# A change to a kernel

A Trainium2 kernel in raw Bass. Each change is traced through the code before it is run; then its result is given, and at the end why.

## The inputs

From the reference program:

~~~python
D_MODEL = 1024
BATCH = 1
SEQ = 256
DEPTH = 1
N_MEM = 256
SC_WIDTH = D_MODEL
SC_KERNEL = 3
CF_WIDTH = D_MODEL
CF_KERNEL = 31
XA_HEADS = 4
XA_HEAD_DIM = D_MODEL // XA_HEADS
PEER_HEADS = 8
PEER_NKEYS = 128
PEER_TOPK = 16
PEER_QDIM = 256
PEER_HALF = PEER_QDIM // 2
PEER_EXPERTS = PEER_NKEYS * PEER_NKEYS
PEER_CHUNK = 128
IN_COLS = 3 * SC_WIDTH + 2 * CF_WIDTH + 2 * D_MODEL
EPS = 1e-6
N_HEADS_A = 8
N_KV_A = 2
HEAD_DIM_A = 64
WINDOW = 128
BLOCK = 128
N_HEADS_B = 8
QK_NOPE = 64
QK_ROPE = 32
V_DIM_B = 64
Q_LORA = 256
KV_LORA = 128
ROPE_THETA = 10000.0
D_FF = 4 * D_MODEL
WIDTH_A = N_HEADS_A * HEAD_DIM_A
WIDTH_B = N_HEADS_B * V_DIM_B
KV_WIDTH_A = N_KV_A * HEAD_DIM_A
Q_HEAD_B = QK_NOPE + QK_ROPE
KV_HEAD_B = QK_NOPE + V_DIM_B
SPLITS = (D_MODEL, D_MODEL, WIDTH_A, KV_WIDTH_A, KV_WIDTH_A, Q_LORA, KV_LORA, QK_ROPE)
D_IN = int(sum(SPLITS))
SPLIT_IDX = tuple(int(i) for i in np.cumsum(SPLITS)[:-1])
_drawn_inputs = setup_inputs
def setup_inputs(seed=0):
    out = dict(first_inputs(seed))
    for name, value in second_inputs(seed + 1).items():
        if name != "x":
            out[name + "_2"] = value
    return out
def setup_inputs(seed=0):
    import zlib
    import numpy as np
    out = dict(_drawn_inputs(seed))
    spreads = {}
    factors = {'cf_b_pw1': 2.769,
     'cf_ln_g': 2.745,
     'cf_ln_b': 2.704,
     'norm_xa_g': 5.932,
     'norm_mem_g': 4.809,
     'q_a_norm_2': 7.439,
     'kv_a_norm_2': 4.657,
     'post_norm_mix_2': 3.743,
     'pre_norm_mlp_2': 12.825,
     'post_norm_mlp_2': 16.539,
     'sinks_2': 5.993}
    for name, (base, spread) in spreads.items():
        noise = np.random.default_rng([zlib.crc32(name.encode()), seed]).standard_normal(out[name].shape)
        drawn = base * np.exp(spread * noise) if base else spread * noise
        out[name] = __import__('jax').numpy.asarray(drawn.astype(out[name].dtype))
    for name, factor in factors.items():
        out[name] = (out[name] * factor).astype(out[name].dtype)
    return out
~~~

## The kernel

This version passes the check below. Parts that the changes do not touch are left out, as marked.

~~~python
from contextlib import ExitStack
import concourse.bass as bass
from concourse import mybir
F32, F32R, BF16 = mybir.dt.float32, mybir.dt.float32r, mybir.dt.bfloat16
I32, U32 = mybir.dt.int32, mybir.dt.uint32
ALU = mybir.AluOpType
ACT = mybir.ActivationFunctionType
AX = mybir.AxisListType.X
P = 128
SEQ = 256
D = 1024
DT = D // P
NC = SEQ // P
EPS = 1e-6
SCK, CFK = 3, 31
XH, XHD = 4, 256
PH, NKEYS, TOPK = 8, 128, 16
HA, HDA, KVA = 8, 64, 2
HB, NOPE, ROPE = 8, 64, 32
QHB, KVHB = NOPE + ROPE, 128
FF = 4096
RING, SLOT = 3, 2048
LEAD = 2
PAIRS = PH // 2
SEEN = 3 * P
ROWS_EARLY, ROWS_LATE = 5, 11
GROUP = 4
DIAGS = 8
# ... lines 29 to 43 left out
VEC_AT, NVEC = {}, 0
for _name, _n in VECS:
    VEC_AT[_name] = NVEC
    NVEC += _n
CONSTS = [("ident", P), ("band", SEEN), ("causal", SEEN), ("rot", P), ("freq", 1), ("iota", TOPK)]
CONST_AT, NCONST = {}, 0
# ... lines 50 to 57 stand in the diff
    p, split = [], {}
    def add(weight, blocks, name, per, engine, first=0):
        for n, b in enumerate(blocks):
            p.append((weight, b, [(name, first + n * per + j) for j in range(per)], engine))
    def other(name, n, engine, first=0):
        p.append((None, 0, [(name, first + i) for i in range(n)], engine))
# ... lines 64 to 79 left out
    add("w_xo", range(4), "xo", 2, "dve")
    for pair in range(PAIRS):
        add("w_peer_q", [2 * pair, 2 * pair + 1], "pq", 2, "act", 4 * pair)
# ... lines 83 to 107 stand in the diff
            if t % 2 == 0:
                split[gate_tile(t + 1)] = "w_in_2", t // 2
                p.append(("w_in_2", t // 2, [gate_tile(t)], "act"))
# ... lines 111 to 115 left out
    for half in range(2):
# ... lines 117 to 119 left out
PLAN, SECOND_OF = plan()
LOADS = [(weight, b) for weight, b, _, _ in PLAN if weight]
LOAD_AT = {key: i for i, key in enumerate(LOADS)}
TILES = [(name, i, engine) for _, _, tiles, engine in PLAN for name, i in tiles]
TILE_AT = {(name, i): t for t, (name, i, _) in enumerate(TILES)}
LOAD_OF = {tile: LOAD_AT[weight, b] for weight, b, tiles, _ in PLAN if weight for tile in tiles}
LOAD_OF.update((tile, LOAD_AT[key]) for tile, key in SECOND_OF.items())
LAST_TILE = [max(TILE_AT[tile] for tile in LOAD_OF if LOAD_OF[tile] == i) for i in range(len(LOADS))]
# ... lines 128 to 132 left out
BEFORE_GATHERS = LOAD_OF["pq", 15]
DVE_BUSY = ([("w_in", b) for b in (*range(12), *range(20, 28))]
            + [("w_kv", b) for b in range(4, 8)] + [("cf_w_pw2", b) for b in range(2)]
# ... lines 136 to 144 stand in the diff
NORMS = [("mix", 8), ("mem", 8), ("ln_mean", 8), ("ln_var", 8), ("xa", 8), ("peer", 8), ("post_mix", 8), ("mlp", 8), ("post_mlp", 8)]
SQUARES = [(name, k) for name, k in NORMS if name != "ln_mean"]
ROOTS = [name for name, _ in NORMS if name != "ln_mean"]
NORM_AT = {name: i for i, (name, _) in enumerate(NORMS)}
NORMED = {}
_n = 0
for _name, _k in NORMS:
    if _name not in ("ln_mean", "xa", "mlp"):
        _n += _k
# ... lines 154 to 161 stand in the diff
_n = 0
for _name, (_k, _, _, _) in SPLITS.items():
    _n += _k
# ... lines 165 to 167 left out
    return sum(n for _, n in SQUARES[:ROOTS.index(name)]) + k + 1
def split_count(name, k):
    return SPLIT_ENDS[name] - SPLITS[name][0] + k + 1
UNITS = [("x", h) for h in range(XH)] + [("a", h) for h in range(HA)] + [("b", h) for h in range(HB)]
PV_TILES = {"a": "apv", "b": "bpv"}
U2 = NC * SEQ
def two_blocks(nc, T):
    ctx = ExitStack()
    with ctx:
        def sem(name):
            return ctx.enter_context(nc.semaphore(name))
        def sb(name, words, dt=F32):
            return ctx.enter_context(nc.sbuf_tensor(name, [P, words], dt))
        W = DT * SEQ
# ... lines 182 to 186 left out
        h_norm = sb("h_norm", W)
        squares = sb("squares", W)
        zeros = sb("zeros", P)
        mean_d = sb("mean_d", P)
        mean_q = sb("mean_q", P)
        mean_kv = sb("mean_kv", P)
        rstd = sb("rstd", SEQ)
        root_buf = sb("root_buf", SEQ)
        eps = sb("eps", 1)
# ... lines 196 to 206 left out
        probs_t = squares[:, 0:2 * U2]
# ... lines 208 to 214 left out
        def shared(*tensors):
            with ExitStack() as scope:
                return [scope.enter_context(nc.sbuf_tensor(name, [P, words], dt)) for name, words, dt in tensors]
        K2 = 2 * TOPK
        (rows_late,) = shared(("rows_late", ROWS_LATE * 2 * D, F32))
# ... lines 220 to 230 left out
        x_hi = [sb("x_hi_a", W, F32R), x_hi_b]
        x_lo = [sb("x_lo_a", W, F32R), x_lo_b]
# ... lines 233 to 248 left out
        def h_piece(c, k):
            return squares[:, c * D + k * P:c * D + (k + 1) * P]
        def h_tile(k):
            return squares[:].rearrange("p (c t s) -> p t c s", c=NC, t=DT)[:, k]
        def by_chunk(tile):
            return tile.rearrange("p (c s) -> p c s", c=NC)
        late_places = list(range(RING))
        for load in range(BEFORE_GATHERS - RING + 1, BEFORE_GATHERS + 1):
            late_places += [RING + load % RING, 2 * RING + load % RING]
        late_places += [3 * RING, 3 * RING + 1]
        def expert_rows(k):
            if k < ROWS_EARLY:
# ... lines 261 to 272 stand in the diff
        o_b = q_a
        (hid_hi, hid_lo, hid) = shared(("hid_hi", FH * SEQ, F32R), ("hid_lo", FH * SEQ, F32R), ("hid", 4 * SEQ, F32))
        x_hi.append(hid_hi)
        x_lo.append(hid_lo)
        psum = [ctx.enter_context(nc.psum_tensor(f"bank{i}", [P, 512], F32)) for i in range(8)]
        ACC = psum[0:4]
        STAT, SCORE, TRANS = psum[4], psum[5:7], (psum[7], psum[4])
        Y_ACC = [psum[5:7], (psum[4], psum[7])]
        H_STAT, X_STAT = psum[5], psum[6]
        TAP_ACC = psum[5:7]
        SHORT_ACC, RSTD_PS = psum[7][:, 0:SEQ], psum[7][:, SEQ:2 * SEQ]
        def v(name, i=0, n=1):
            at = VEC_AT[name] + i
            return vec[:, at:at + n]
        def k_of(name, lo=0, hi=None):
            at = CONST_AT[name]
# ... lines 289 to 291 left out
        def ct(buf, i, width=SEQ):
            return buf[:, i * width:(i + 1) * width]
# ... lines 294 to 299 stand in the diff
        x_lo_ready = sem("x_lo_ready")
        hid_ready = sem("hid_ready")
# ... lines 302 to 309 left out
        acc_ready = sem("acc_ready")
        acc_freed = {"act": sem("acc_freed_by_act"), "dve": sem("acc_freed_by_dve")}
# ... lines 312 to 317 left out
        dve_step = sem("dve_step")
        rope_arg = sem("rope_arg")
        rope_ready = sem("rope_ready")
# ... lines 321 to 331 left out
        pt_copied = sem("pt_copied")
# ... lines 333 to 343 left out
        rows_free = sem("rows_free")
# ... lines 345 to 351 left out
        x_stat = sem("x_stat")
        x_rooted = sem("x_rooted")
        h_ready = sem("h_ready")
        residual_scaled = sem("residual_scaled")
        lora_squared = sem("lora_squared")
        lora_normed = sem("lora_normed")
# ... lines 358 to 364 left out
        def wait_drained(eng, name, i):
            engine, n = FREE_ORDER[TILE_AT[name, i]]
            eng.wait_ge(acc_freed[engine], n)
        def wait_tile(eng, name, i):
            eng.wait_ge(acc_ready, TILE_AT[name, i] + 1)
# ... lines 370 to 381 stand in the diff
            sp.dma_start(x_res[:].rearrange("p (t s) -> p t s", t=DT),
# ... lines 383 to 392 stand in the diff
            sp.dma_start(const[:], T["consts"]).then_inc(const_landed, 16)
            sp.dma_start(mem_raw.rearrange("p (t s) -> p t s", t=DT),
                         T["mem_t"].rearrange("(t p) s -> p t s", p=P)).then_inc(mem_landed, 16)
            sp.dma_start(pos_i, T["positions_2"].to_broadcast([P, SEQ])).then_inc(pos_landed, 16)
            sp.dma_start(pos_ci[:], T["positions_col"]).then_inc(pos_landed, 16)
# ... lines 398 to 405 stand in the diff
                sp.wait_ge(residual_added, DT + tiles.stop)
                sp.dma_start(T["out_t"].rearrange("(t p) s -> p t s", p=P)[:, tiles],
                             x_res[:].rearrange("p (t s) -> p t s", t=DT)[:, tiles]).then_inc(out_stored, 16)
            sp.wait_ge(out_stored, 32)
        @block.gpsimd
        def _(pool):
            g = nc.gpsimd
            g.memset(mean_d[:], 1.0 / D).then_inc(filled, 1)
            g.memset(mean_q[:], 1.0 / 256).then_inc(filled, 1)
            g.memset(mean_kv[:], 1.0 / 128).then_inc(filled, 1)
# ... lines 416 to 418 left out
            g.memset(eps_squared[:], EPS * EPS).then_inc(filled, 1)
            g.memset(eps[:], EPS).then_inc(filled, 1)
# ... lines 421 to 427 stand in the diff
            def gathers(head, stage_at, first=False):
                if not first:
# ... lines 430 to 448 left out
            gathers(1, stages[1])
            with pool.Fori(1, NC * PAIRS) as p:
# ... lines 451 to 457 stand in the diff
                    pool.wait_ge(s_front, u - 1)
                g.tensor_scalar(seen(alibi, u), dist[:], -float(2.0 ** (-(h + 1.0) * 8.0 / HA)), None,
                                ALU.mult).then_inc(alibi_scaled, 1)
                pool.wait_ge(alibi_scaled, u - XH + 1)
                g.tensor_tensor(seen(alibi, u), seen(alibi, u), k_of("band"), ALU.add).then_inc(alibi_ready, 1)
            subtract_to(len(LOADS))
        @block.tensor
        def _(pe):
            tile = [0]
            def open_tile(name, i):
                t = tile[0]
                assert TILE_AT[name, i] == t, (name, i, t)
                if t >= 4:
                    engine, n = FREE_ORDER[t - 4]
                    pe.wait_ge(acc_freed[engine], n)
                tile[0] += 1
                return ACC[t % 4]
            def slot(name, b):
                i = LOAD_AT[name, b]
# ... lines 477 to 482 stand in the diff
                return ct(x_hi[pair], first + k)[:, cols], ct(x_lo[pair], first + k)[:, cols]
            def three(out, stationary, moving, first, last):
                (s_hi, s_lo), (m_hi, m_lo) = stationary, moving
                nc.tensor.matmul(out, s_hi, m_hi, start=first, stop=False)
                nc.tensor.matmul(out, s_hi, m_lo, start=False, stop=False)
                return nc.tensor.matmul(out, s_lo, m_hi, start=False, stop=last)
            def linear(name, which, wname, b, x, kt, cols, lo=0, rows=P, first_k=0, after=None):
                w = slot(wname, b)
                for j, i in enumerate(which):
                    out = open_tile(name, i)
                    for k in range(kt):
                        at = k * cols + lo + j * P
                        mm = three(out[0:rows, 0:SEQ], [half[:, at:at + rows] for half in w],
                                   halves(x, first_k + k), k == 0, k == kt - 1)
                    mm.then_inc(acc_ready, 1)
                    if after is not None:
                        after(i)
# ... lines 500 to 553 left out
            def scores(u):
# ... lines 555 to 564 left out
                for c in range(NC):
                    mm = nc.tensor.matmul(SCORE[u % 2][:, SEEN_BY[c]], q[:, c * P:(c + 1) * P], k[:, 0:(c + 1) * P],
                                          start=True, stop=True)
                mm.then_inc(s_ready, 1)
            def transpose_probs(u):
                pe.wait_ge(p_ready, u + 1)
                pe.wait_ge(pt_copied, u - 1)
                for n in range(3):
                    mm = nc.tensor.transpose(ct(TRANS[u % 2], n, P), ct(seen(probs, u), n, P), ident)
                mm.then_inc(pt_ready, 1)
# ... lines 575 to 581 stand in the diff
                    values, row, at, width = v_a, P, (h // 4) * HDA, HDA
                else:
                    r = slice(NOPE * (h % 2), NOPE * (h % 2) + NOPE)
                    values, row, at, width = v_b, D, h * KVHB + NOPE, NOPE
                nc.tensor.matmul(out[r, 0:SEQ], values[:, at:at + width], pt[:, 0:SEQ], start=True, stop=False)
                nc.tensor.matmul(out[r, P:SEQ], values[:, row + at:row + at + width], pt[:, SEQ:SEEN],
                                 start=False, stop=True).then_inc(acc_ready, 1)
# ... lines 589 to 681 left out
            def lora_stat(name, kt, ones, first):
                out = open_tile(name, 0)
                for k in range(kt):
                    pe.wait_ge(lora_squared, first + k + 1)
# ... lines 686 to 728 stand in the diff
                        wait_drained(pe, "qb", h)
                        nc.tensor.matmul(out[0:QHB, 0:SEQ], rot, ct(q_b, h)[NOPE:QHB, :],
# ... lines 731 to 746 stand in the diff
                    if i == 0:
                        wait_drained(pe, "qa", 0)
                    elif i == 2:
                        wait_drained(pe, "qa", 1)
                    elif i == 4:
                        wait_drained(pe, "qa", 3)
# ... lines 753 to 776 left out
        def _(act):
# ... lines 778 to 786 left out
            def split_hi(x, k, ready, src, **scale):
                _, pair, first, reader = SPLITS[x]
                if reader is not None and k == 0:
                    act.wait_ge(acc_ready, TILE_AT[reader] + 1)
                ready(k)
                s.activation(ct(x_hi[pair], first + k), src, ACT.Copy, **scale).then_inc(x_hi_ready, 1)
            def split_all(x, ready, src, at=0):
                for k in range(SPLITS[x][0]):
                    split_hi(x, k, ready, ct(src, at + k))
            n_hi = [0]
# ... lines 797 to 811 stand in the diff
            def drained_tile(name, of=lambda k: k):
                return lambda k: wait_drained(act, name, of(k))
# ... lines 814 to 822 left out
            def drain(name, i, out, func=ACT.Copy, width=SEQ, bias=None, rows=slice(0, P)):
                ahead(name, i)
                wait_tile(act, name, i)
                more = {} if bias is None else {"bias": bias}
                s.activation(out, acc(name, i, width)[rows, :], func, **more).then_inc(acc_freed["act"], 1)
# ... lines 828 to 843 left out
            def exponents(u):
                kind, h = UNITS[u]
                act.wait_ge(s_front, u + 1)
                for c in range(NC):
# ... lines 848 to 851 left out
                    if kind == "a":
                        s.activation(sink_e[:, at:at + 1], v("sinks_2", h), ACT.Exp,
                                     bias=neg_max[:, at:at + 1]).then_inc(s_sink, 1)
            def normalise(u):
                act.wait_ge(inverse_ready, u - XH + 1)
                for c in range(NC):
                    at = NC * (u % 2) + c
# ... lines 859 to 861 left out
            def copy_transposed(u):
                act.wait_ge(pt_ready, u + 1)
# ... lines 864 to 870 stand in the diff
            round_to(0)
            root("mix")
            split_all("h1", normed_tile("mix"), h_norm)
            round_to(1)
            for b in range(4):
                for i in range(2 * b, 2 * b + 2):
                    drain("g", i, ct(sig, i), ACT.Sigmoid, bias=v("cf_b_pw1", 8 + i))
# ... lines 878 to 932 left out
                square_tile("peer", i, drained_tile("xo"), x_res)
            root("peer")
            split_all("peer", normed_tile("peer"), h_norm)
# ... lines 936 to 948 left out
            def head(g_, side, groups=None):
                for q, (lo, hi) in enumerate(groups or [(at, at + GROUP) for at in range(0, TOPK, GROUP)]):
                    act.wait_ge(dotted, g_ * TOPK + hi)
                    s.activation(gel[:, lo:hi], pre[:, side * TOPK + lo:side * TOPK + hi], ACT.Gelu).then_inc(gelu_done, 1)
                    act.wait_ge(weight_ready, g_ * (TOPK // GROUP) + (q + 1))
                    for k in range(lo, hi):
# ... lines 955 to 963 stand in the diff
                    s.activation(squares[:, c * D + half * 512:c * D + (half + 1) * 512].rearrange("p (t s) -> p t s", t=4),
                                 x_half(c, half), ACT.Square).then_inc(x_squared, 1)
            def root_of_h(c):
                act.wait_ge(x_stat, 2 * c + 1)
                if c:
                    act.wait_ge(residual_scaled, DT)
                s.activation(pos_row[:, 0:P], H_STAT[:, 0:P], ACT.Sqrt, bias=eps_squared[:, 0:1]).then_inc(x_rooted, 1)
# ... lines 971 to 987 left out
            head(NC * PH - 2, 0)
            head(NC * PH - 1, 1, LAST_GROUPS)
# ... lines 990 to 1000 stand in the diff
                    ins = s.activation(ct(k_a, kv)[half * HDA:(half + 1) * HDA, :],
                                       acc("ka", 0)[kv * HDA:(kv + 1) * HDA, :], ACT.Copy)
                    if kv == KVA - 1 and half == 1:
# ... lines 1004 to 1059 stand in the diff
                if i < HA + HB:
                    exponents(u)
                if 1 <= i <= HA + HB:
# ... lines 1063 to 1066 left out
            split_all("ob", drained_tile("bpv", lambda k: 2 * k + 1), o_b)
            for name, gate in (("ga", gate_a), ("gb", gate_b)):
                wait_drained(act, name, DT - 1)
                for half in range(2):
                    at = ct(gate, half, 4 * SEQ)
# ... lines 1072 to 1099 left out
        def _(dve):
# ... lines 1101 to 1113 left out
            def split_lo(x, k, src, gain=None):
                _, pair, first, reader = SPLITS[x]
                if reader is not None and k == 0:
                    dve.wait_ge(acc_ready, TILE_AT[reader] + 1)
                dve.wait_ge(x_hi_ready, split_count(x, k))
                out, hi = ct(x_lo[pair], first + k), ct(x_hi[pair], first + k).bitcast(F32)
                if gain is None:
                    ins = w_.tensor_tensor(out, src, hi, ALU.subtract)
                else:
                    ins = w_.scalar_tensor_tensor(out=out, in0=src, scalar=v(gain, k), in1=hi,
                                                  op0=ALU.mult, op1=ALU.subtract)
                ins.then_inc(x_lo_ready, 1)
# ... lines 1126 to 1128 left out
            def norm_split(name, src, gain, dst, x):
                rstd_of(name)
                k = NORMS[NORM_AT[name]][1]
                for i in range(k + 1):
# ... lines 1133 to 1135 left out
                    if i:
                        split_lo(x, i - 1, ct(dst, i - 1))
            n_lo = [0]
# ... lines 1139 to 1148 stand in the diff
                return done(ins, acc_freed["dve"])
            dve.wait_ge(vec_landed, 16)
            subtract_to(0)
# ... lines 1152 to 1438 left out
            def products(g_, c, side, pieces=(), last=False):
# ... lines 1440 to 1444 left out
                for k in range(TOPK):
                    dve.wait_ge(rows_landed[k], g_ * 16 + 16)
# ... lines 1447 to 1449 left out
                                            accum_out=pre[:, side * TOPK + k:side * TOPK + k + 1]).then_inc(dotted, 1)
                    if last:
# ... lines 1452 to 1460 stand in the diff
                    if k >= GROUP and k % GROUP == 1:
                        weigh(k // GROUP - 1, k // GROUP * GROUP - GROUP, k // GROUP * GROUP)
# ... lines 1463 to 1480 left out
            def h_of(c, k):
                w_.scalar_tensor_tensor(out=h_piece(c, k), in0=x_piece(c, k), scalar=gain_h[:, k:k + 1],
                                        in1=rstd[:, 0:P], op0=ALU.mult, op1=ALU.mult).then_inc(h_ready, 1)
# ... lines 1484 to 1507 left out
            with dve.Fori(PAIRS + 2, NC * PAIRS - 1) as p:
                pair(p, 1)
# ... lines 1510 to 1563 stand in the diff
                elif i == 15:
# ... lines 1565 to 1570 stand in the diff
                u = XH + i
                if i < HA + HB:
# ... lines 1573 to 1582 left out
                wait_tile(dve, "oa", i)
                dve.wait_ge(gates_open, 1 + i // 4)
                freed(w_.tensor_tensor(ct(gate_a, i), acc("oa", i), ct(gate_a, i), ALU.mult))
# ... lines 1586 to 1588 left out
                wait_tile(dve, "ob", i)
                dve.wait_ge(gates_open, 3 + i // 4)
                dve.wait_ge(*freed(w_.tensor_tensor(ct(gate_b, i), acc("ob", i), ct(gate_b, i), ALU.mult)))
# ... lines 1592 to 1639 left out
def host_tiles(w, cols, rows=None):
    import numpy as np
    k, n = w.shape
    rows = rows or k
# ... lines 1644 to 1653 left out
    half = ROPE // 2
# ... lines 1655 to 1662 left out
def kernel(**inputs):
# ... lines 1664 to 1686 left out
    for name, cols, rows in (("w_in", 256, D), ("w_kv", 256, D), ("sc_w_out", 256, D), ("cf_w_pw2", 256, D),
                             ("w_mix_out", 256, D), ("w_q", 256, D), ("w_xo", 256, D), ("w_peer_q", 256, D),
                             ("w_o_a_2", 512, 512), ("w_o_b_2", 512, 512), ("w_out_2", 256, D), ("w_up_2", 256, D),
                             ("w_down_2", P, FH * P), ("w_q_b_2", HB * QHB, 2 * P), ("w_kv_b_2", HB * KVHB, P)):
        arrays[name] = host_tiles(one[name], cols, rows)
    whole = one["w_in_2"].shape[1] // 256 * 256
    arrays["w_in_2"] = host_tiles(one["w_in_2"][:, :whole], 256)
    arrays["w_in_2_tail"] = host_tiles(one["w_in_2"][:, whole:], one["w_in_2"].shape[1] - whole)
    nc = bacc.Bacc("TRN2", target_bir_lowering=False, num_devices=1)
    T = {name: nc.dram_tensor(name + "_dram", x.shape, mybir.dt.from_np(x.dtype), kind="ExternalInput").ap()
         for name, x in arrays.items()}
    T["out_t"] = nc.dram_tensor("out_dram", (D, SEQ), F32, kind="ExternalOutput").ap()
# ... lines 1699 to 1701 left out
~~~

## The check

Each version is built for the chip and then run in the instruction-level simulator with its race detector on. The run must end, and the outputs must be finite and agree with the reference within bounds. A version can fail by a data race, a semaphore race, a deadlock, NaN or inf, wrong values, a read of memory that it has not written, or a refusal by the build. The simulator fills memory that was never written with NaN and refuses most reads of bytes that still belong to an earlier tile.

## Change 1, to the kernel above

~~~diff
--- before.py
+++ after.py
@@ -50,8 +50,8 @@
 for _name, _n in CONSTS:
     CONST_AT[_name] = NCONST
     NCONST += _n
-ROTATED = {6: 0, 7: 2, 8: 4, 9: 6}
-GATE_TILES = {4: (0, 1), 16: (12, 13), 17: (14,), 18: (15,), **{i: (i - 4,) for i in range(6, 16)}}
+ROTATED = {5: 0, 6: 2, 7: 4, 8: 6}
+GATE_TILES = {16: (11, 12), 17: (13, 14), 18: (15,), **{i: (i - 5,) for i in range(5, 16)}}
 def gate_tile(t):
     return ("ga", "gb")[t // DT], t % DT
 def plan():
@@ -83,25 +83,28 @@
         other("score", NC, "act", NC * pair)
         if pair == 0:
             other("htok", 4, "act")
+    p.append(("w_in_2_tail", 0, [("ckv", 0), ("kr", 0)], "act"))
+    add("w_in_2", [11], "cq", 2, "act")
+    other("kv_square", 1, "act")
     p.append(("w_in_2", 10, [("ka", 0), ("va", 0), ("va", 1)], "act"))
+    other("q_square", 1, "act")
     add("w_in_2", [8], "qa", 2, "act")
+    split["vb", 3] = "w_kv_b_2", 0
+    split["qb", HB - 1] = "w_q_b_2", 0
     for i in range(HA + HB + 3):
         if i >= 3:
             other(("apv", "bpv")[(i - 3) // HA], 1, "dve", (i - 3) % HA)
         if i == 0:
-            p.append(("w_in_2_tail", 0, [("ckv", 0), ("kr", 0)], "act"))
+            add("w_in_2", [9], "qa", 2, "act", 2)
         elif i == 1:
-            add("w_in_2", [9], "qa", 2, "act", 2)
+            p.append(("w_kv_b_2", 0, [("kn", h) for h in range(HB)], "act"))
         elif i == 2:
-            other("kv_square", 1, "act")
-            add("w_in_2", [11], "cq", 2, "act")
+            other("vb", 4, "act")
         elif i == 3:
-            p.append(("w_kv_b_2", 0, [("kn", h) for h in range(HB)] + [("vb", n) for n in range(4)], "act"))
+            other("krot", 1, "dve")
+            p.append(("w_q_b_2", 0, [("qb", h) for h in range(HB // 2)], "act"))
         elif i == 4:
-            other("q_square", 1, "act")
-            other("krot", 1, "dve")
-        elif i == 5:
-            p.append(("w_q_b_2", 0, [("qb", h) for h in range(HB)], "act"))
+            other("qb", HB // 2, "act", HB // 2)
         elif i in ROTATED:
             other("qrot", 2, "dve", ROTATED[i])
         for t in GATE_TILES.get(i, ()):
@@ -136,9 +139,25 @@
             + [("w_peer_q", b) for b in range(2, 6)]
             )
 BY_DVE = range(LOAD_OF["pq", 12], LOAD_OF["gb", 7])
-LO_BY = []
+WHOLE = range(BEFORE_GATHERS + 1, LOAD_OF["gb", 7] + 1)
+SLOTS = 9
+WHOLE_SLOT = dict(zip(WHOLE, [*range(SLOTS), 0, 1, 2, 7, 8, 6]))
+OCCUPANT, WHOLE_USE = {}, {}
+for _n, _i in enumerate(WHOLE):
+    _at = WHOLE_SLOT[_i]
+    WHOLE_USE[_i] = 1 + sum(WHOLE_SLOT[_j] == _at for _j in WHOLE[:_n])
+    OCCUPANT[_at] = _i
+def slots_of(i):
+    first = (i - (BEFORE_GATHERS - RING + 1)) % RING
+    return i % RING, RING + 2 * first, RING + 2 * first + 1
+LO_BY, HI_COUNT, RAW_COUNT = [], [], []
 _seen = {"dve": 0, "pool": 0}
 for _i in range(len(LOADS)):
+    HI_COUNT.append(_i + 1 - sum(_j <= _i for _j in WHOLE))
+    RAW_COUNT.append(sum(_j % RING == _i % RING and _j not in WHOLE for _j in range(_i + 1)))
+    if _i in WHOLE:
+        LO_BY.append(None)
+        continue
     _e = "pool" if _i % 3 == 2 and _i not in BY_DVE or LOADS[_i] in DVE_BUSY else "dve"
     _seen[_e] += 1
     LO_BY.append((_e, _seen[_e]))
@@ -154,8 +173,7 @@
         NORMED[_name] = _n
 SPLITS = {"h1": (8, 0, 0, None), "mem": (8, 1, 0, None), "sc": (8, 0, 0, ("gcf", 7)), "pw": (8, 1, 0, ("k", 7)),
           "merge": (8, 0, 0, ("sc", 7)), "xa": (8, 1, 0, ("pw", 7)), "o": (8, 0, 0, ("mix", 7)),
-          "peer": (8, 1, 0, ("q", 7)), "h2": (8, 0, 0, ("xo", 7)), "kv": (1, 1, 0, ("pq", 15)),
-          "q": (2, 1, 1, ("pq", 15)), "oa": (4, 1, 0, ("qb", 7)), "ob": (4, 1, 4, ("qb", 7)),
+          "peer": (8, 1, 0, ("q", 7)), "oa": (4, 1, 0, ("qb", 7)), "ob": (4, 1, 4, ("qb", 7)),
           "wo": (8, 0, 0, ("gb", 7)), "mlp": (8, 1, 0, ("ob", 7)), "hid0": (FH, 2, 0, None),
           "hid1": (FH, 2, 0, ("down", 7))}
 SPLIT_ENDS = {}
@@ -261,12 +279,12 @@
                 return rows_early[:, k * 2 * D:(k + 1) * 2 * D]
             at = late_places[k - ROWS_EARLY]
             return rows_late[:, at * 2 * D:(at + 1) * 2 * D]
-        (gate_a, gate_b, q_a, k_a, v_a, c_q, c_kv, k_r, q_b, k_b, v_b, o_a) = shared(
+        (gate_a, gate_b, q_a, k_a, v_a, c_q, c_kv, k_r, q_b, k_b, v_b, o_a, alibi) = shared(
             ("gate_a", W, F32), ("gate_b", W, F32), ("q_a", 4 * SEQ, F32), ("k_a", KVA * SEQ, F32),
             ("v_a", NC * P, F32), ("c_q", 2 * SEQ, F32), ("c_kv", SEQ, F32), ("k_r", SEQ, F32),
-            ("q_b", HB * SEQ, F32), ("k_b", HB * SEQ, F32), ("v_b", NC * D, F32), ("o_a", 4 * SEQ, F32))
-        alibi = squares[:, 2 * U2:]
-        lora_squares = h_norm
+            ("q_b", HB * SEQ, F32), ("k_b", HB * SEQ, F32), ("v_b", NC * D, F32), ("o_a", 4 * SEQ, F32),
+            ("alibi", 2 * U2, F32))
+        lora_squares, seen_t = h_norm[:, 0:2 * U2], h_norm[:, 2 * U2:]
         def seen(buf, u):
             return buf[:, (u % 2) * U2:(u % 2) * U2 + SEEN]
         SEEN_BY = (slice(0, P), slice(P, SEEN))
@@ -294,6 +312,7 @@
         def acc(name, i, width=SEQ):
             return ACC[TILE_AT[name, i] % 4][:, 0:width]
         raw_landed = [sem(f"raw_landed{i}") for i in range(RING)]
+        whole_landed = [sem(f"whole_landed{i}") for i in range(SLOTS)]
         w_hi_ready = sem("w_hi_ready")
         w_lo_ready = {"dve": sem("w_lo_by_dve"), "pool": sem("w_lo_by_pool")}
         x_hi_ready = sem("x_hi_ready")
@@ -370,12 +389,19 @@
         def ring(buf, i):
             words = T[LOADS[i][0]].shape[2]
             return buf[:, (i % RING) * SLOT:(i % RING) * SLOT + words]
+        def wait_halves_free(eng, i):
+            if i >= RING and i - RING not in WHOLE:
+                eng.wait_ge(acc_ready, LAST_TILE[i - RING] + 1)
+            elif i - RING in WHOLE:
+                eng.wait_ge(acc_ready, max(LAST_TILE[OCCUPANT[at]] for at in slots_of(i)[1:]) + 1)
         def w_lo_split(eng, api, i):
-            eng.wait_ge(w_hi_ready, i + 1)
-            if i >= RING:
-                eng.wait_ge(acc_ready, LAST_TILE[i - RING] + 1)
+            eng.wait_ge(w_hi_ready, HI_COUNT[i])
+            wait_halves_free(eng, i)
             api.tensor_tensor(ring(w_lo, i), ring(raw, i), ring(w_hi, i).bitcast(F32),
                               ALU.subtract).then_inc(w_lo_ready[LO_BY[i][0]], 1)
+        def whole(i):
+            at = late_places[WHOLE_SLOT[i]] * 2 * D
+            return rows_late[:, at:at + T[LOADS[i][0]].shape[2]]
         block = ctx.enter_context(nc.Block())
         @block.sync
         def _(sp):
@@ -383,10 +409,20 @@
                          T["x_t"].rearrange("(t p) s -> p t s", p=P)).then_inc(x_landed, 16)
             def load(i):
                 name, b = LOADS[i]
-                if i >= RING:
+                if i >= RING and i - RING not in WHOLE:
                     engine, n = LO_BY[i - RING]
                     sp.wait_ge(w_lo_ready[engine], n)
+                elif i - RING in WHOLE:
+                    sp.wait_ge(acc_ready, LAST_TILE[OCCUPANT[i % RING]] + 1)
                 sp.dma_start(ring(raw, i), T[name][b]).then_inc(raw_landed[i % RING], 16)
+            def load_whole(i):
+                name, b = LOADS[i]
+                n, at = i - WHOLE[0], WHOLE_SLOT[i]
+                if n < SLOTS:
+                    sp.wait_ge(rows_free, NC * PH * TOPK - TOPK + DIAGS + ROWS_EARLY + max(n + 1, RING))
+                else:
+                    sp.wait_ge(acc_ready, LAST_TILE[WHOLE[at]] + 1)
+                sp.dma_start(whole(i), T[name][b]).then_inc(whole_landed[at], 16)
             sp.dma_start(vec[:], T["vecs"]).then_inc(vec_landed, 16)
             load(0)
             load(1)
@@ -398,8 +434,9 @@
             sp.dma_start(subkeys[:].rearrange("p (a n) -> p a n", a=2), T["subkeys_t"].rearrange("a c n -> c a n")).then_inc(subkeys_landed, 16)
             for i in range(2, BEFORE_GATHERS + 1):
                 load(i)
-            sp.wait_ge(rows_free, NC * PH * TOPK - TOPK + DIAGS + ROWS_EARLY + RING)
-            for i in range(BEFORE_GATHERS + 1, len(LOADS)):
+            for i in WHOLE:
+                load_whole(i)
+            for i in range(WHOLE.stop, len(LOADS)):
                 load(i)
             for half in range(2):
                 tiles = slice(half * DT // 2, (half + 1) * DT // 2)
@@ -421,7 +458,7 @@
             n_lo = [0]
             def subtract_to(last):
                 while n_lo[0] <= min(last, len(LOADS) - 1):
-                    if LO_BY[n_lo[0]][0] == "pool":
+                    if n_lo[0] not in WHOLE and LO_BY[n_lo[0]][0] == "pool":
                         w_lo_split(pool, g, n_lo[0])
                     n_lo[0] += 1
             subtract_to(BEFORE_GATHERS)
@@ -451,7 +488,6 @@
                 pool.wait_ge(experts_known, p + 1)
                 gathers(p * 2, stages[0])
                 gathers(p * 2 + 1, stages[1])
-            pool.wait_ge(x_lo_ready, split_count("h2", DT - 1))
             for u in range(XH, XH + HA):
                 _, h = UNITS[u]
                 if u >= XH + 2:
@@ -477,6 +513,20 @@
                 engine, n = LO_BY[i]
                 pe.wait_ge(w_lo_ready[engine], n)
                 return ring(w_hi, i), ring(w_lo, i)
+            def whole_slot(name, b):
+                i = LOAD_AT[name, b]
+                pe.wait_ge(whole_landed[WHOLE_SLOT[i]], 16 * WHOLE_USE[i])
+                return whole(i)
+            def linear_whole(name, which, wname, b, cols, lo=0, rows=P):
+                w = whole_slot(wname, b)
+                for j, i in enumerate(which):
+                    out = open_tile(name, i)
+                    for k in range(DT):
+                        at = k * cols + lo + j * P
+                        pe.wait_ge(h_ready, DT + k + 1)
+                        mm = nc.tensor.matmul(by_chunk(out[0:rows, 0:SEQ]), w[:, at:at + rows], h_tile(k),
+                                              start=(k == 0), stop=(k == DT - 1))
+                    mm.then_inc(acc_ready, 1)
             def halves(x, k, cols=slice(0, SEQ)):
                 _, pair, first, _ = SPLITS[x]
                 pe.wait_ge(x_lo_ready, split_count(x, k))
@@ -575,7 +625,7 @@
             def sum_values(u):
                 kind, h = UNITS[u]
                 pe.wait_ge(pt_copied, u + 1)
-                pt = seen(probs_t, u)
+                pt = seen(seen_t, u)
                 out = open_tile(PV_TILES[kind], h)
                 if kind == "a":
                     r = slice(HDA * (h % 2), HDA * (h % 2) + HDA)
@@ -686,43 +736,44 @@
                     mm = nc.tensor.matmul(out[:, 0:SEQ], ones[:], ct(lora_squares, first + k),
                                           start=(k == 0), stop=(k == kt - 1))
                 mm.then_inc(acc_ready, 1)
-            def latent_keys_values():
-                w = slot("w_kv_b_2", 0)
+            def latent_keys():
+                w = whole_slot("w_kv_b_2", 0)
+                pe.wait_ge(lora_normed, 1)
                 for h in range(HB):
                     out = open_tile("kn", h)
-                    three(out[0:NOPE, 0:SEQ], [half[:, h * KVHB:h * KVHB + NOPE] for half in w], halves("kv", 0),
-                          True, True).then_inc(acc_ready, 1)
+                    nc.tensor.matmul(out[0:NOPE, 0:SEQ], w[:, h * KVHB:h * KVHB + NOPE], c_kv[:],
+                                     start=True, stop=True).then_inc(acc_ready, 1)
+            def latent_values():
+                w = whole_slot("w_kv_b_2", 0)
                 for c in range(NC):
                     for part in range(2):
                         out = open_tile("vb", 2 * c + part)
-                        three(out[:, :], halves("kv", 0, slice(c * P, (c + 1) * P)),
-                              [half[:, part * 512:(part + 1) * 512] for half in w], True, True).then_inc(acc_ready, 1)
-            def latent_queries():
-                w = slot("w_q_b_2", 0)
-                for h in range(HB):
+                        nc.tensor.matmul(out[:, :], c_kv[:, c * P:(c + 1) * P], w[:, part * 512:(part + 1) * 512],
+                                         start=True, stop=True).then_inc(acc_ready, 1)
+            def latent_queries(heads):
+                w = whole_slot("w_q_b_2", 0)
+                for h in heads:
                     out = open_tile("qb", h)
                     for k in range(2):
+                        pe.wait_ge(lora_normed, 2 + k)
                         at = k * HB * QHB + h * QHB
-                        mm = three(out[0:QHB, 0:SEQ], [half[:, at:at + QHB] for half in w], halves("q", k), k == 0, k == 1)
+                        mm = nc.tensor.matmul(out[0:QHB, 0:SEQ], w[:, at:at + QHB], ct(c_q, k),
+                                              start=(k == 0), stop=(k == 1))
                     mm.then_inc(acc_ready, 1)
             def beside_attention(i):
                 if i == 0:
-                    linear("ckv", range(1), "w_in_2_tail", 0, "h2", DT, P + ROPE)
-                    linear("kr", range(1), "w_in_2_tail", 0, "h2", DT, P + ROPE, lo=P, rows=ROPE)
+                    linear_whole("qa", range(2, 4), "w_in_2", 9, 256)
                 elif i == 1:
-                    linear("qa", range(2, 4), "w_in_2", 9, "h2", DT, 256)
+                    latent_keys()
                 elif i == 2:
-                    lora_stat("kv_square", 1, mean_kv, 0)
-                    linear("cq", range(2), "w_in_2", 11, "h2", DT, 256)
+                    latent_values()
                 elif i == 3:
-                    latent_keys_values()
-                elif i == 4:
-                    lora_stat("q_square", 2, mean_q, 1)
                     wait_drained(pe, "kr", 0)
                     out = open_tile("krot", 0)
                     nc.tensor.matmul(out[0:QHB, 0:SEQ], rot, k_r[NOPE:QHB, :], start=True, stop=True).then_inc(acc_ready, 1)
-                elif i == 5:
-                    latent_queries()
+                    latent_queries(range(HB // 2))
+                elif i == 4:
+                    latent_queries(range(HB // 2, HB))
                 elif i in ROTATED:
                     for h in (ROTATED[i], ROTATED[i] + 1):
                         out = open_tile("qrot", h)
@@ -731,16 +782,21 @@
                                          start=True, stop=True).then_inc(acc_ready, 1)
                 for t in GATE_TILES.get(i, ()):
                     name, n = gate_tile(t)
-                    linear(name, [n], "w_in_2", t // 2, "h2", DT, 256, lo=(t % 2) * P)
-            linear("ka", range(1), "w_in_2", 10, "h2", DT, 256)
-            w = slot("w_in_2", 10)
+                    linear_whole(name, [n], "w_in_2", t // 2, 256, lo=(t % 2) * P)
+            linear_whole("ckv", range(1), "w_in_2_tail", 0, P + ROPE)
+            linear_whole("kr", range(1), "w_in_2_tail", 0, P + ROPE, lo=P, rows=ROPE)
+            linear_whole("cq", range(2), "w_in_2", 11, 256)
+            lora_stat("kv_square", 1, mean_kv, 0)
+            linear_whole("ka", range(1), "w_in_2", 10, 256)
+            w = whole_slot("w_in_2", 10)
             for c in range(NC):
                 out = open_tile("va", c)
                 for k in range(DT):
-                    mm = three(out[:, 0:P], halves("h2", k, slice(c * P, (c + 1) * P)),
-                               [half[:, k * 256 + P:(k + 1) * 256] for half in w], k == 0, k == DT - 1)
+                    mm = nc.tensor.matmul(out[:, 0:P], h_piece(c, k), w[:, k * 256 + P:(k + 1) * 256],
+                                          start=(k == 0), stop=(k == DT - 1))
                 mm.then_inc(acc_ready, 1)
-            linear("qa", range(2), "w_in_2", 8, "h2", DT, 256)
+            lora_stat("q_square", 2, mean_q, 1)
+            linear_whole("qa", range(2), "w_in_2", 8, 256)
             for i in range(HA + HB + 3):
                 u = XH + i
                 if i < HA + HB:
@@ -797,15 +853,17 @@
             def ahead(name, i):
                 if (name, i) in LOAD_OF:
                     at = LOAD_OF[name, i]
-                    round_to(min(at + LEAD, BEFORE_GATHERS) if at <= BEFORE_GATHERS else at + LEAD)
+                    if at not in WHOLE:
+                        round_to(min(at + LEAD, BEFORE_GATHERS) if at <= BEFORE_GATHERS else at + LEAD)
             def round_to(last):
                 while n_hi[0] <= min(last, len(LOADS) - 1):
                     i = n_hi[0]
-                    act.wait_ge(raw_landed[i % RING], 16 * (i // RING + 1))
-                    if i >= RING:
-                        act.wait_ge(acc_ready, LAST_TILE[i - RING] + 1)
+                    n_hi[0] += 1
+                    if i in WHOLE:
+                        continue
+                    act.wait_ge(raw_landed[i % RING], 16 * RAW_COUNT[i])
+                    wait_halves_free(act, i)
                     s.activation(ring(w_hi, i), ring(raw, i), ACT.Copy).then_inc(w_hi_ready, 1)
-                    n_hi[0] += 1
             def normed_tile(norm_name):
                 first = NORMED[norm_name] - dict(NORMS)[norm_name]
                 return lambda k: act.wait_ge(normed, first + k + 1)
@@ -864,7 +922,7 @@
                 if u >= XH + 2:
                     kind, h = UNITS[u - 2]
                     wait_tile(act, PV_TILES[kind], h)
-                s.activation(seen(probs_t, u), TRANS[u % 2][:, 0:SEEN], ACT.Copy).then_inc(pt_copied, 1)
+                s.activation(seen(seen_t, u), TRANS[u % 2][:, 0:SEEN], ACT.Copy).then_inc(pt_copied, 1)
             act.wait_ge(x_landed, 16)
             square("mix", lambda k: None, x_res)
             act.wait_ge(filled, 8)
@@ -955,9 +1013,6 @@
                         act.wait_ge(rows_free, g_ * TOPK + (k + 1))
                         s.activation(ct(diag, k % DIAGS, P), ident, ACT.Copy,
                                      scale=weight[:, side * TOPK + k:side * TOPK + k + 1]).then_inc(diag_ready, 1)
-                    if groups and q in (2, 3):
-                        act.wait_ge(rows_free, g_ * TOPK + DIAGS + ROWS_EARLY + RING + 2 * (q - 2) + 1)
-                        round_to(BEFORE_GATHERS + q - 1)
             def square_x(c):
                 for half in range(2):
                     act.wait_ge(y_added, 2 * c + half + 1)
@@ -990,11 +1045,21 @@
             s.activation(sink_e[:, 0:1], eps[:, 0:1], ACT.Sqrt)
             square_x(1)
             root_of_h(1)
-            for k in range(DT):
-                act.wait_ge(h_ready, DT + k + 1)
-                s.activation(by_chunk(ct(x_hi[0], k)), h_tile(k), ACT.Copy).then_inc(x_hi_ready, 1)
             root_of_x(1)
-            ahead("ka", 0)
+            def square_lora(name, n, first, latent):
+                wait_drained(act, name, n)
+                s.activation(ct(lora_squares, first + n), ct(latent, n), ACT.Square).then_inc(lora_squared, 1)
+            def root_of_lora(name):
+                wait_tile(act, name, 0)
+                s.activation(root_buf[:], acc(name, 0), ACT.Sqrt, bias=eps[:, 0:1]).then_inc(acc_freed["act"], 1)
+            drain("ckv", 0, c_kv[:])
+            square_lora("ckv", 0, 0, c_kv)
+            wait_tile(act, "kr", 0)
+            s.activation(k_r[NOPE:QHB, :], acc("kr", 0)[0:ROPE, :], ACT.Copy).then_inc(acc_freed["act"], 1)
+            for i in range(2):
+                drain("cq", i, ct(c_q, i))
+                square_lora("cq", i, 1, c_q)
+            root_of_lora("kv_square")
             wait_tile(act, "ka", 0)
             for kv in range(KVA):
                 for half in range(2):
@@ -1004,56 +1069,38 @@
                         ins.then_inc(acc_freed["act"], 1)
             for i in range(NC):
                 drain("va", i, v_a[:, i * P:(i + 1) * P], width=P)
+            act.wait_ge(lora_normed, 1)
+            root_of_lora("q_square")
             for i in range(2):
                 drain("qa", i, ct(q_a, i))
-            def root_of_lora(name):
-                wait_tile(act, name, 0)
-                s.activation(root_buf[:], acc(name, 0), ACT.Sqrt, bias=eps[:, 0:1]).then_inc(acc_freed["act"], 1)
             def beside_attention(i):
                 if i == 0:
-                    drain("ckv", 0, c_kv[:])
-                    ahead("kr", 0)
-                    wait_tile(act, "kr", 0)
-                    s.activation(k_r[NOPE:QHB, :], acc("kr", 0)[0:ROPE, :], ACT.Copy).then_inc(acc_freed["act"], 1)
-                    wait_drained(act, "ckv", 0)
-                    s.activation(ct(lora_squares, 0), c_kv[:], ACT.Square).then_inc(lora_squared, 1)
-                elif i == 1:
                     for n in range(2, 4):
                         drain("qa", n, ct(q_a, n))
-                elif i == 2:
-                    root_of_lora("kv_square")
-                    split_hi("kv", 0, lambda k: act.wait_ge(lora_normed, 1), c_kv[:])
-                    for n in range(2):
-                        drain("cq", n, ct(c_q, n))
-                    for n in range(2):
-                        wait_drained(act, "cq", n)
-                        s.activation(ct(lora_squares, 1 + n), ct(c_q, n), ACT.Square).then_inc(lora_squared, 1)
-                elif i == 3:
+                elif i == 1:
                     for h in range(HB):
-                        ahead("kn", h)
                         wait_tile(act, "kn", h)
                         s.activation(ct(k_b, h)[0:NOPE, :], acc("kn", h)[0:NOPE, :], ACT.Copy).then_inc(acc_freed["act"], 1)
+                elif i == 2:
                     for c in range(NC):
                         for half in range(2):
                             drain("vb", 2 * c + half, v_b[:, c * D + half * 512:c * D + (half + 1) * 512], width=512)
-                elif i == 4:
-                    root_of_lora("q_square")
-                    for n in range(2):
-                        split_hi("q", n, lambda k: act.wait_ge(lora_normed, 2 + k), ct(c_q, n))
-                elif i == 5:
-                    wait_drained(act, "krot", 0)
-                    for h in range(HB):
-                        s.activation(ct(k_b, h)[NOPE:QHB, :], k_r[NOPE:QHB, :], ACT.Copy).then_inc(rope_ready, 1)
-                    for h in range(HB):
-                        ahead("qb", h)
+                elif i in (3, 4):
+                    for h in range(HB // 2 * (i - 3), HB // 2 * (i - 2)):
                         wait_tile(act, "qb", h)
                         s.activation(ct(q_b, h)[0:QHB, :], acc("qb", h)[0:QHB, :], ACT.Copy).then_inc(acc_freed["act"], 1)
+                    if i == 4:
+                        wait_drained(act, "krot", 0)
+                        for h in range(HB):
+                            s.activation(ct(k_b, h)[NOPE:QHB, :], k_r[NOPE:QHB, :], ACT.Copy).then_inc(rope_ready, 1)
                 for t in GATE_TILES.get(i, ()):
                     name, n = gate_tile(t)
                     drain(name, n, ct((gate_a, gate_b)[t // DT], n))
                 if i == 13:
                     split_all("oa", drained_tile("apv", lambda k: 2 * k + 1), o_a)
-                if i == 18:
+                if i == 15:
+                    round_to(LOAD_OF["oa", 0])
+                elif i == 18:
                     ahead("oa", 0)
             for i in range(HA + HB + 3):
                 u = XH + i
@@ -1139,10 +1186,11 @@
             def ahead(name, i):
                 if (name, i) in LOAD_OF:
                     at = LOAD_OF[name, i]
-                    subtract_to(min(at + LEAD, BEFORE_GATHERS) if at <= BEFORE_GATHERS else at + LEAD)
+                    if at not in WHOLE:
+                        subtract_to(min(at + LEAD, BEFORE_GATHERS) if at <= BEFORE_GATHERS else at + LEAD)
             def subtract_to(last):
                 while n_lo[0] <= min(last, len(LOADS) - 1):
-                    if LO_BY[n_lo[0]][0] == "dve":
+                    if n_lo[0] not in WHOLE and LO_BY[n_lo[0]][0] == "dve":
                         w_lo_split(dve, w_, n_lo[0])
                     n_lo[0] += 1
             def freed(ins):
@@ -1452,9 +1500,6 @@
                         for q, (lo, hi) in enumerate(LAST_GROUPS):
                             if k == hi - 1:
                                 weigh(q, lo, hi)
-                                if q == 3:
-                                    dve.wait_ge(rows_free, g_ * TOPK + DIAGS + ROWS_EARLY + RING + 2)
-                                    subtract_to(BEFORE_GATHERS + 1)
                         continue
                     if k >= 3 and k % 2:
                         next(pieces, None)
@@ -1510,54 +1555,31 @@
             products(NC * PH - 2, 1, 0, finish(NC * PAIRS - 1))
             products(NC * PH - 1, 1, 1, last=True)
             take_y(1)
-            subtract_to(BEFORE_GATHERS + 2)
             dve.wait_ge(x_rooted, 3)
             link(w_.reciprocal(rstd[:, 0:P], pos_row[:, 0:P]))
             dve.wait_ge(x_stat, 4)
-            h_of(1, 0)
             for k in range(DT):
-                if k + 1 < DT:
-                    h_of(1, k + 1)
-                dve.wait_ge(x_hi_ready, split_count("h2", k))
-                w_.tensor_tensor(by_chunk(ct(x_lo[0], k)), h_tile(k), by_chunk(ct(x_hi[0], k).bitcast(F32)),
-                                 ALU.subtract).then_inc(x_lo_ready, 1)
-            ahead("ka", 0)
-            ahead("qa", 0)
+                h_of(1, k)
             def rotate(name, i, raw_rows):
                 wait_tile(dve, name, i)
                 link(w_.tensor_tensor(turns[r, :], acc(name, i)[r, :], sin_t[r, :], ALU.mult))
                 link(w_.tensor_tensor(raw_rows, raw_rows, cos_t[r, :], ALU.mult))
                 dve.wait_ge(*freed(w_.tensor_tensor(raw_rows, raw_rows, turns[r, :], ALU.add)))
-            def norm_lora(name, x, gain, latent):
+            def norm_lora(name, kt, gain, latent):
                 wait_drained(dve, name, 0)
                 link(w_.reciprocal(rstd[:], root_buf[:]))
-                for n in range(SPLITS[x][0]):
+                for n in range(kt):
                     done(w_.scalar_tensor_tensor(out=ct(latent, n), in0=ct(latent, n), scalar=v(gain, n), in1=rstd[:],
                                                  op0=ALU.mult, op1=ALU.mult), lora_normed)
-                for n in range(SPLITS[x][0]):
-                    split_lo(x, n, ct(latent, n))
+            norm_lora("kv_square", 1, "kv_a_norm_2", c_kv)
+            norm_lora("q_square", 2, "q_a_norm_2", c_q)
             def beside_attention(i):
-                if i == 0:
-                    ahead("ckv", 0)
-                elif i == 1:
-                    ahead("qa", 2)
-                elif i == 2:
-                    norm_lora("kv_square", "kv", "kv_a_norm_2", c_kv)
-                    ahead("cq", 0)
-                elif i == 3:
-                    ahead("kn", 0)
-                elif i == 4:
-                    norm_lora("q_square", "q", "q_a_norm_2", c_q)
+                if i == 3:
                     dve.wait_ge(rope_ready, 2)
                     rotate("krot", 0, k_r[r, :])
-                elif i == 5:
-                    ahead("qb", 0)
                 elif i in ROTATED:
                     for h in (ROTATED[i], ROTATED[i] + 1):
                         rotate("qrot", h, ct(q_b, h)[r, :])
-                for t in GATE_TILES.get(i, ()):
-                    if t % 2 == 0:
-                        ahead(*gate_tile(t))
                 if i == 13:
                     wait_drained(dve, "apv", HA - 1)
                     split_all("oa", o_a)
@@ -1565,6 +1587,8 @@
                     dve.wait_ge(x_rooted, 4)
                     link(w_.reciprocal(pos_row[:, P:2 * P], pos_row[:, P:2 * P]))
                     dve.wait_ge(*scale_residual(1, pos_row))
+                elif i == 16:
+                    subtract_to(LOAD_OF["oa", 0])
                 elif i == 18:
                     ahead("oa", 0)
             for i in range(HA + HB + 3):
~~~

### Trace

1. Hunks in order.
- Plan: tail, `w_in_2` 11, 10 and 8 precede the loop; 9, `w_kv_b_2` and `w_q_b_2` follow at i=0, 1, 3; `ROTATED` and `GATE_TILES` shift.
- `WHOLE`, `SLOTS`, `OCCUPANT`, `slots_of`, `HI_COUNT`, `RAW_COUNT`: fp32 weights unsplit in nine `rows_late` places.
- `SPLITS` loses `h2`, `kv`, `q`.
- `alibi` joins the shared group; `seen_t` and `lora_squares` halve `h_norm`.
- `whole_landed` added; SP gains `load_whole`; Pool drops its `h2` wait.
- PE: `linear_whole` and single fp32 latent matmuls.
- ACT and DVE: rounding, splits and lora work moved or removed.

2. Do plan, PE and drains agree on tile order? Plan before the loop: ckv, kr, cq0, cq1, kv_square, ka, va0, va1, q_square, qa0, qa1. PE issues that order, and ACT drains it: ckv, kr, cq, `root_of_lora("kv_square")`, ka, va, `root_of_lora("q_square")`, qa. In the loop: qa2-3, kn0-7, vb0-3, krot then qb0-3, qb4-7, then qrot pairs at i=5..8 and one gate per trip. i=15 gives t=10, i=16 gives 11 and 12, i=17 gives 13 and 14, i=18 gives 15. All agree, so the assert in `open_tile` holds.

3. Does the slot list have the right length? n=0..6 are tail, 11, 10, 8, 9, kv_b, q_b; n=7..14 are the eight gate blocks. That is 15 against nine plus `0, 1, 2, 7, 8, 6`. `LAST_TILE` is kr for n=0, vb3 for n=5 and qb7 for n=6, the last two through the new `split` entries. Widths are 1280, 2048, 1024 or 1536 words, within a 2048-word place.

4. Are gathered rows still live when a weight overwrites them? `load_whole` waits `NC * PH * TOPK - TOPK + DIAGS + ROWS_EARLY + max(n + 1, RING)`. ACT writes diagonal k, which reuses buffer k-8, after `rows_free >= g_ * TOPK + (k + 1)`, so the semaphore leads the finished rows by 8. For n=0 the finished count is 248, covering row 5 of the last head; for n=8 it is 254, covering row 13. Weight n uses `late_places[n]`, the place of row 5+n. The largest wait, 262, is reachable.

5. Reuse of places: n=9, 10, 11 wait on `WHOLE[0..2]`; n=12 on `WHOLE[7]` (t=1, i=6), n=13 on `WHOLE[8]` (t=3, i=8), n=14 on `WHOLE[6]` (qb7, i=4). `WHOLE[at]` is the first occupant in every case. A second load starts only after the first one's readers, so no two DMAs in flight share a `whole_landed` semaphore, and the 16 and 32 targets are unambiguous.

6. Return to the ring. Let S be `WHOLE.stop`. S minus (`BEFORE_GATHERS` - 2) is 18, so S has halves 3 and 4 (n=3, n=4), S+1 has 5 and 6 (n=5, n=14), S+2 has 7 and 8 (n=12, n=13). Raw slots wait on n=9, 10 or 11, finished by i=14. At i=15 ACT's `round_to(LOAD_OF["oa", 0])` therefore waits on nothing later than gb1. At i=18 S+1 needs t=15; ACT drains that gate before `ahead("oa", 0)`. DVE may also wait there, but t=15 needs only the tile four back, bpv6, freed by DVE at i=17. No cycle. `RAW_COUNT` and `HI_COUNT` omit exactly the loads that no longer increment.

7. Does h survive in `squares`? The h tile spans all 2048 words and is read until t=15. The old occupants, the transposed probabilities and `alibi`, have moved: `copy_transposed` and `sum_values` both use `seen_t`. `linear_whole` waits `h_ready` at DT+k+1; chunk 0 gave the first eight increments. The `va` matmuls carry no wait of their own but follow `ka` on PE, which waited for all eight.

8. Are the operands legal? `w` and `h_tile(k)` are both F32 in SBUF, partition dim first; output is two 128-column runs in one bank. Single fp32 matmuls replace hi/lo products. Groups open with `start` on the first k and each has its own bank, so no `has_written` bits are cleared under another group, as the Trainium skill's PSUM page warns.

9. Lora chain. `lora_squared` goes ckv 1, cq 2 and 3; `lora_stat` waits 1, then 2 and 3. Could `root_buf` be overwritten early? ACT holds `act.wait_ge(lora_normed, 1)` before the q root, and DVE's reciprocal precedes that increment. `rstd` rewritten by `norm_lora`: ckv waited for all of `h_of(1, k)`, and kv_square follows ckv. For q, its root follows `lora_normed` 1. Ordered.

10. Rotation: krot at i=3 needs kr drained and `rope_ready` 2; ACT copies `k_r` into `k_b` at i=4 after `wait_drained(act, "krot", 0)`. qb3 needs krot freed, which DVE does with nothing later outstanding. Heads 0 and 1 rotate at i=5, before their scores at i=8.

11. `x_hi[1]`: `oa` waits qb7 at i=13, long after the gathered rows. `wo` on pair 0 still waits gb7. The counters lose `h2`, `kv` and `q` on both sides.

12. What orders Pool's first `alibi` writes? `pool.wait_ge(x_lo_ready, split_count("h2", DT - 1))` is gone, and u=4, 5 have no `s_front` wait; Pool may write them right after the last `gathers`. The group without `alibi` holds 55 KiB, so `alibi` lies at 55 to 59 KiB of a shared base. Which peer-phase buffer, if any, lies there is in lines left out, as are the rest of the shared groups and what else views the upper half of `h_norm`. Later trips are bounded by `pool.wait_ge(s_front, u - 1)`. The SBUF total cannot be formed; growth of this group is 4 KiB.

13. PSUM: scores at i=0 write bank 5, the old `H_STAT`; PE waits qa0 drained, which ACT does after both roots. No collision.

14. Weighing. Every slot, count and tile order in print closes. The riskiest new access that can be followed is the weight DMA into row places, closed by the `rows_free` wait. The early `alibi` write, unordered on Pool, remains an open possibility of a race, with space behind it; neither is shown by a printed line. The forecast is a pass with moderate confidence.

Verdict before the run: it passes the check (chance of passing: 66 in 100).

### Result

The version passed the check. It also gave the right result on a Trainium2 chip.

## Why change 1 passed

A near version failed with a data race:

~~~text
RaceCondition: Single-core race (core 0)
WRITE(squares) without proper synchronization with prior op READ(squares) which is PE instruction #5295, but this WRITE is only synchronized with PE instructions through #5294.
Prior Instruction I-6256 :  PE Matmult out=[dt.float32@bank6_set:[[512, 128], [1, 128]]] in=[dt.float32@squares_set+1024:[[2048, 128], [1, 128]], dt.float32@mean_d_set:[[128, 128], [1, 128]]] start_tensor_calc=True stop_tensor_calc=False tile_size=(128, 128) tile_position=(0, 0) 
[cut]
~~~

From that version to this one:

~~~diff
--- before.py
+++ after.py
@@ -1558,4 +1558,5 @@
             dve.wait_ge(x_rooted, 3)
             link(w_.reciprocal(rstd[:, 0:P], pos_row[:, 0:P]))
+            dve.wait_ge(x_stat, 4)
             for k in range(DT):
                 h_of(1, k)
~~~

The easiest break is `squares` changing hands. For chunk 1, `square_x` puts the squares of x into `squares[:, c * D + ...]`, and PE sums them with `mean_d` into `X_STAT`, which is `psum[6]`. DVE's `h_of(1, k)` then overwrites the same half through `h_piece(c, k)`. What keeps this right is the unchanged line `dve.wait_ge(x_stat, 4)`, between the reciprocal and the rewritten loop.

The near version lacks exactly that line. Its message names a PE Matmult that reads `squares_set+1024` (c = 1, D = 1024) and `mean_d_set` into `bank6_set`: the first matmul of the x statistic. The write is likely that of `h_of(1, 0)`; the message does not give its instruction.

The remaining `dve.wait_ge(x_rooted, 3)` follows ACT's `root_of_h(1)`, whose only wait on `x_stat` is for 2*1+1 = 3, the h statistic. That fits "only synchronized with PE instructions through #5294", one short of #5295. Count 4 likely marks the end of the x statistic; PE's increments are in left-out lines.

The rule, from the code and the message: a semaphore orders only the reads issued up to its increment. Before the change the same wait stood ahead of `h_of(1, 0)`.

The trace in hindsight. The forecast was right. No step's conclusion is false; in step 10, i=8 is the trip of head 0's scores only, and head 1's come at i=9, later still. Steps 4 to 6, which followed the weight DMAs through slots 0 to 8, did most to support it: recounted, the largest `rows_free` target is 240 + 13 + 9 = 262, and t=15 does follow bpv6 by four tiles. The pass was not fully earned: step 7 asked whether h survives in `squares` but covered only the transposed probabilities and `alibi`, never the x squares that PE was still summing. Step 4's lead of 8 and step 12 rested partly on left-out lines. The result settles for the simulator step 12's doubts over the early `alibi` write and the space; the right result on the chip is a separate run.

To carry over. When a change rewrites the loop that refills a buffer, check the last reader of its previous contents on every engine, and that the wait before the first write counts past that reader and not only past an earlier result from the same queue.
